# A change to a kernel

A Trainium2 kernel in Tile. Each change is traced through the code before it is run; then its result is given, and at the end why.

## The inputs

From the reference program:

~~~python
D_MODEL = 1024
BATCH = 1
SEQ = 256
DEPTH = 1
HEAD_DIM = 64
N_GROUPS = 4
GROUP_WIDTH = D_MODEL // N_GROUPS
H_FOX = GROUP_WIDTH // HEAD_DIM
H_DIFF = GROUP_WIDTH // HEAD_DIM
DIFF_QK_DIM = HEAD_DIM // 2
H_DSA = GROUP_WIDTH // HEAD_DIM
H_IDX = 4
D_IDX = 64
K_SEL_MAX = 256
CONV_CH = GROUP_WIDTH
CONV_WIDTH = 31
Q_BLOCK = 128
NUM_BUCKETS = 32
MAX_DISTANCE = 128
N_BIAS_HEADS = H_DIFF + H_DSA
N_EXPERTS = 32
TOP_K = 4
D_FF = D_MODEL
SWIGLU_LIMIT = 7.0
SWIGLU_ALPHA = 1.702
FORGET_BIAS_INIT = 4.0
DEEPNORM_ALPHA = (2 * DEPTH) ** 0.25
DEEPNORM_BETA = (8 * DEPTH) ** -0.25
LN_EPS = 1e-5
IN_WIDTHS = (GROUP_WIDTH, GROUP_WIDTH, GROUP_WIDTH, H_FOX,
             GROUP_WIDTH, GROUP_WIDTH, GROUP_WIDTH,
             GROUP_WIDTH, GROUP_WIDTH, GROUP_WIDTH, H_IDX * D_IDX, D_IDX, H_IDX,
             2 * CONV_CH)
N_IN = sum(IN_WIDTHS)
SPLIT_POINTS = tuple(sum(IN_WIDTHS[:i + 1]) for i in range(len(IN_WIDTHS) - 1))
V_SLOTS = (2, 6, 9)
F_SLOT = 3
~~~

The reference program's inputs, by name, type and shape:

~~~text
x: float32 [1, 256, 1024]
rel_bias: float32 [32, 8]
w_in: float32 [1, 1024, 3144]
forget_b: float32 [1, 4]
diff_lambda: float32 [1, 4, 32]
diff_norm_g: float32 [1, 64]
conv_w: float32 [1, 31, 256]
conv_b: float32 [1, 256]
conv_ln_g: float32 [1, 256]
conv_ln_b: float32 [1, 256]
w_out: float32 [1, 1024, 1024]
ln1_g: float32 [1, 1024]
ln1_b: float32 [1, 1024]
router_w: float32 [1, 1024, 32]
router_b: float32 [1, 32]
w_gu: float32 [1, 32, 1024, 2048]
b_gu: float32 [1, 32, 2048]
w_down: float32 [1, 32, 1024, 1024]
b_down: float32 [1, 32, 1024]
ln2_g: float32 [1, 1024]
ln2_b: float32 [1, 1024]
~~~

## The kernel

This version passes the check below. Parts that the changes do not touch are left out, as marked.

~~~python
import math
from contextlib import ExitStack
import numpy as np
import concourse.bass as bass
import concourse.tile as tile
from concourse import mybir
from concourse.bass import ds
import concourse._compat as _compat
def _warn_once_fixed(msg, *args, **kwargs):
    pass
_compat.warn_once_per_call_stack = _warn_once_fixed
_compat.log.warn_once_per_call_stack = _warn_once_fixed
try:
    bass.log.warn_once_per_call_stack = _warn_once_fixed
except Exception:
    pass
F32 = mybir.dt.float32
I32 = mybir.dt.int32
AF = mybir.ActivationFunctionType
OP = mybir.AluOpType
AX = mybir.AxisListType
PSUM = bass.MemoryType.PSUM
PE, DVE, ACT, SP = (mybir.EngineType.PE, mybir.EngineType.DVE, mybir.EngineType.Activation,
                    mybir.EngineType.SP)
L, D, E, SLOTS = 256, 1024, 32, 32
ALPHA = 2 ** 0.25
EPS = 1e-5
LAMBDA_INIT = 0.8 - 0.6 * math.exp(0.0)
NEG = -1e30
BIG = 3e38
RING = 16
SLOT = 2048
_W = (256, 256, 256, 4, 256, 256, 256, 256, 256, 256, 256, 64, 4, 512)
_N = ("fq", "fk", "fv", "ff", "dq", "dk", "dv", "sq", "sk", "sv", "iq", "ik", "iw", "cu")
_OFF = {n: (sum(_W[:i]), w) for i, (n, w) in enumerate(zip(_N, _W))}
CHUNKS = (("iq",), ("ik", "ik", "iw", "ff"), ("cu", 0), ("cu", 1), ("sq",), ("sk",), ("sv",), ("fv",), ("fq",), ("fk",),
          ("dq",), ("dk",), ("dv",))
def _cols(c):
    if len(c) == 2:
        o = _OFF[c[0]][0] + 256 * c[1]
        return [(o, 256)]
    return [_OFF[n] for n in c]
CW = [sum(w for _, w in _cols(c)) for c in CHUNKS]
NWI = len(CHUNKS)
_CONST = [("ident", 128), ("tri", 128), ("ones", 128), ("strict", 128), ("iota", 32), ("causal", 256),
          ("krow", 32), ("kcol", 2), ("sigma", 32), ("rep", 128), ("qmask", 4)]
_PAR = [("fb", 4), ("rb", 32), ("lam", 128), ("dng", 64), ("cw", 62), ("cb", 2), ("clg", 2), ("clb", 2),
        ("g1", 8), ("b1", 8), ("rw", 256)]
PK = {}
_o = 0
for _n, _w in _CONST + _PAR:
    PK[_n] = (_o, _w)
    _o += _w
PKW = _o
_big = list(range(5, 26, 3))
_rest = [p for p in range(4, E) if p not in _big]
SIGMA = list(range(E))
for _k, _p in enumerate(_big + _rest):
    SIGMA[_p] = 4 + _k
NPASS = [min(8, -(-min(L, 4 * L // max(1, _r - 3)) // 32)) if _r >= 4 else 8 for _r in SIGMA]
def _buckets():
    n = np.arange(L)
    nf = np.maximum(n, 1).astype(np.float32)
    large = 16 + (np.log(nf / np.float32(16)) / np.float32(math.log(128 / 16)) * np.float32(16)).astype(np.int32)
    return np.where(n < 16, n, np.minimum(large, 31))
def layout(x, rel_bias, w_in, forget_b, diff_lambda, diff_norm_g, conv_w, conv_b, conv_ln_g, conv_ln_b,
           w_out, ln1_g, ln1_b, router_w, router_b, w_gu, b_gu, w_down, b_down, ln2_g, ln2_b):
    f = np.float32
    A = {}
    A["xt"] = np.ascontiguousarray(x[0].T.reshape(8, 128, L).transpose(1, 0, 2))
    A["xs"] = np.ascontiguousarray(x[0].reshape(2, 128, D).transpose(1, 0, 2))
    for i, c in enumerate(CHUNKS):
        w = np.concatenate([w_in[0][:, o:o + n] for o, n in _cols(c)], axis=1)
        A[f"wi{i}"] = np.ascontiguousarray(w.reshape(8, 128, CW[i]).transpose(1, 0, 2)).reshape(128, 8 * CW[i])
    wo = w_out[0].reshape(4, 2, 128, D)[[2, 3, 0, 1]].transpose(0, 2, 1, 3)
    A["wo"] = np.ascontiguousarray(wo).reshape(4, 128, SLOT)
    we = np.empty((E, 12, 128, SLOT), f)
    we[:, 0:8].reshape(E, 8, 128, 4, 2, 256)[...] = (
        w_gu[0].reshape(E, 8, 128, 4, 256, 2).transpose(0, 1, 2, 3, 5, 4))
    we[:, 8:12].reshape(E, 2, 2, 128, 2, D)[...] = w_down[0].reshape(E, 2, 2, 2, 128, D).transpose(0, 3, 1, 4, 2, 5)
    A["we"] = we
    A["bg"] = np.ascontiguousarray(b_gu[0].reshape(E, 4, 256, 2).transpose(1, 0, 3, 2)).reshape(128, 512)
    A["bd"] = np.concatenate([b_down[0], ln1_g, ln1_b, ln2_g, ln2_b], axis=0)
    i = np.arange(128)
    P = {}
# ... lines 86 to 89 left out
    k = np.arange(L)
    P["causal"] = np.where(k[None] <= i[:, None] + 128, 0.0, NEG).astype(f)
    P["ones"] = np.ones((128, 128), f)
    e = np.arange(E)
    key = np.where(e < 4, 1e5 * (4 - e), -e)
    P["krow"] = np.broadcast_to(key, (128, E))
    P["kcol"] = np.stack([key, e], axis=1)[i % E]
    P["sigma"] = np.broadcast_to(SIGMA, (128, E))
    P["rep"] = (i[:, None] % E == i[None] % E).astype(f)
    P["qmask"] = (i[:, None] // 32 == np.arange(4)[None]).astype(f)
# ... lines 100 to 111 left out
    t5 = rel_bias[_buckets()[np.maximum(dist, 0)]]
    t5 = np.where((dist >= 0)[..., None], t5, f(NEG)).astype(f)
    A["t5"] = np.ascontiguousarray(t5.transpose(0, 2, 1))
    return A
def body(ctx, tc, nc, A, out, dbg=None):
    pk_p = ctx.enter_context(tc.tile_pool(name="pk", bufs=1))
    ring = ctx.enter_context(tc.tile_pool(name="ring", bufs=RING))
    ps = ctx.enter_context(tc.tile_pool(name="ps", bufs=1, space=PSUM))
    ctx.enter_context(tc.manual_schedule())
    V, S, T, G = nc.vector, nc.scalar, nc.tensor, nc.gpsimd
    def dump(name, t):
        if dbg and name in dbg:
            nc.sync.dma_start(dbg[name], t)
    def bank(tag, shape, name=None):
        return ps.tile(shape, F32, name=name or tag, tag=tag)
    srcs = [(A[f"wi{i}"], 8 * CW[i]) for i in range(len(CHUNKS))] + [(A["wo"][c], SLOT) for c in range(4)]
    srcs += [(A["we"][e, c], SLOT) for e in range(2) for c in range(12)][:RING]
    tiles = []
    def prefetch():
        n = len(tiles)
        if n < len(srcs):
            src, w = srcs[n]
            t = ring.tile([128, SLOT], F32, name="w", tag="w")
            nc.sync.dma_start(t[:, :w], src)
            tiles.append(t)
    pk = pk_p.tile([128, PKW], F32, name="pkt")
    def par(n, a=None):
        o, w = PK[n]
        return pk[:, o:o + w]
    ident = par("ident")
    bg = pk_p.tile([128, 512], F32, name="bg")
    rwg = pk_p.tile([128, 8, 32], F32, name="rwg")
    R1 = pk_p.tile([128, 2, 32], F32, name="R1")
    gates = pk_p.tile([128, 2, 32], F32, name="gates")
    fe = ExitStack()
    fp = fe.enter_context(tc.tile_pool(name="fe", bufs=1))
    fw = fe.enter_context(tc.tile_pool(name="few", bufs=2))
    xt = fp.tile([128, 8, L], F32, name="xt", tag="xt")
    nc.scalar.dma_start(xt, A["xt"])
    prefetch()
    nc.scalar.dma_start(pk, A["pk"])
    for _ in range(RING - 1):
        prefetch()
    t5 = fp.tile([128, 8, L], F32, name="t5", tag="t5")
    nc.gpsimd.dma_start(t5, A["t5"])
    nc.gpsimd.dma_start(bg, A["bg"])
    half = pk_p.tile([128, 4], F32, name="half")
    V.memset(half, -0.5)
    def rsqrt(t):
        G.tensor_tensor(t, t, half[:, :t.shape[1]], op=OP.pow)
    def wi(i):
        return tiles[i][:, :8 * CW[i]].rearrange("p (k n) -> p k n", k=8)
    nbank = [0]
    def mbank(shape, name):
        t = bank(f"m{nbank[0] % 4}", shape, name)
        nbank[0] += 1
        return t
    def projT(i, c0, nb, dst, scale=1.0, width=128):
        w = wi(i)
        p = mbank([128, nb, L], "pj")
        for b in range(nb):
            for k in range(8):
                T.matmul(p[:, b], w[:, k, c0 + b * 128:c0 + (b + 1) * 128], xt[:, k], start=k == 0, stop=k == 7)
        if dst is not None:
            S.activation(dst, p, AF.Copy, scale=scale)
        return p
    def projR(i, c0, n, dst):
        w = wi(i)
        for tb in range(2):
            p = mbank([128, n], "pr")
            for k in range(8):
                T.matmul(p, xt[:, k, tb * 128:(tb + 1) * 128], w[:, k, c0:c0 + n], start=k == 0, stop=k == 7)
            S.activation(dst[:, tb], p, AF.Copy)
    iq = fp.tile([128, 2, L], F32, name="iq", tag="iq")
    ik = fp.tile([128, 1, L], F32, name="ik")
    iwf = fp.tile([128, 2, 8], F32, name="iwf")
# ... lines 188 to 192 left out
    iw16 = fp.tile([128, 2, 4], F32, name="iw16")
    V.tensor_scalar(iw16, iwf[:, :, 0:4], 1.0 / 16, None, op0=OP.mult)
    isc = {}
    for qb in (1, 0):
        kl = 128 * (qb + 1)
        R = pk_p.tile([128, 2, 2, L], F32, name="R", tag="z")
        pp = [bank(f"r{2 * (1 - qb) + par_}", [128, 2, L], "is") for par_ in range(2)]
        for h in range(4):
            r = slice(64 * (h % 2), 64 * (h % 2) + 64)
            T.matmul(pp[h % 2][:, h // 2, :kl], iq[r, h // 2, qb * 128:qb * 128 + 128], ik[r, 0, :kl],
                     start=True, stop=True)
        for par_ in range(2):
            S.activation(R[:, par_, :, :kl], pp[par_][:, :, :kl], AF.Relu)
        sc = fp.tile([128, L], F32, name=f"isc{qb}")[:, :kl]
# ... lines 207 to 211 left out
    def topk(qb):
        sc = isc[qb]
        for r in range(8):
            m8 = fw.tile([128, 8], F32, name="m8", tag="m8")
            V.max(m8, sc)
            V.match_replace(sc, m8, sc, -BIG)
        V.tensor_scalar(sc, sc, -2e38, NEG, op0=OP.is_gt, op1=OP.mult)
    topk(0)
    topk(1)
    dbias = [fp.tile([128, 4, 128], F32, name="dbias0"), t5[:, 4:8]]
# ... lines 222 to 225 left out
    cga = fp.tile([128, 2, 30 + L], F32, name="cga", tag="cga")
# ... lines 227 to 230 left out
    sg = fw.tile([128, 2, L], F32, name="sg", tag="s2")
# ... lines 232 to 234 left out
    cv = fp.tile([128, 2, L], F32, name="cv")
# ... lines 236 to 241 left out
    sq = fp.tile([128, 2, L], F32, name="sq", tag="sq")
    sk = fp.tile([128, 2, L], F32, name="sk", tag="sk")
# ... lines 244 to 247 left out
    sfv = fp.tile([128, 2, 512], F32, name="sfv", tag="sfv")
# ... lines 249 to 252 left out
    yT = fp.tile([128, 8, L], F32, name="yT")
    mx = fp.tile([128, 4, 2, 4], F32, name="mx")
    sm = fp.tile([128, 4, 2, 4], F32, name="sm")
    def scores64(q, k, qb, extra=None):
        kl = 128 * (qb + 1)
        pp = [bank(f"r{a}", [128, 2, L], "sc") for a in range(2)]
        for h in range(4):
            r = slice(64 * (h % 2), 64 * (h % 2) + 64)
            T.matmul(pp[h % 2][:, h // 2, :kl], q[r, h // 2, qb * 128:qb * 128 + 128], k[r, h // 2, :kl],
                     start=True, stop=extra is None)
            if extra is not None:
                extra(pp[h % 2][:, h // 2, :kl], h, qb)
        return pp
    def softmax(gi, qb, srcs_, biases, nm):
        kl = 128 * (qb + 1)
        Pt = fw.tile([128, nm, L], F32, name="Pt", tag="Pt")
        m = mx[:, gi, qb]
        s = sm[:, gi, qb]
        for i in range(nm):
            V.tensor_tensor_reduce(Pt[:, i, :kl], srcs_[i], biases[i], 1.0, -BIG, OP.add, OP.max, m[:, i:i + 1])
        V.tensor_scalar(m, m, -1.0, None, op0=OP.mult)
        for i in range(nm):
            S.activation(Pt[:, i, :kl], Pt[:, i, :kl], AF.Exp, bias=m[:, i:i + 1], accum_out=s[:, i:i + 1])
        V.reciprocal(s, s)
        return Pt, s
# ... lines 278 to 290 left out
    def attn64(gi, q, k, v, v0, biasf, y0, extra=None):
        PT = pk_p.tile([128, 4, 3, 128], F32, name="PT", tag="z")
# ... lines 293 to 300 left out
        py = bank("r2", [128, 2, L], "py")
# ... lines 302 to 308 left out
    fq = fp.tile([128, 2, L], F32, name="fq", tag="iq")
    fk = fp.tile([128, 2, L], F32, name="fk")
# ... lines 311 to 314 left out
    lf = fp.tile([128, 2, 4], F32, name="lf")
    nlf = fp.tile([128, 2, 4], F32, name="nlf")
# ... lines 317 to 319 left out
    V.tensor_tensor(lf, lf, nlf, op=OP.min)
    S.activation(lf, lf, AF.Exp)
    S.activation(lf, lf, AF.Ln, bias=1.0)
    V.scalar_tensor_tensor(nlf, nlf, 0.0, lf, op0=OP.max, op1=OP.add)
    tri = par("tri")
    triw = pk[:, PK["tri"][0]:PK["tri"][0] + L]
    def decay(o, h, qb):
        kl = 128 * (qb + 1)
        T.matmul(o, nlf[:, 0, h:h + 1].to_broadcast([128, 128]), triw[:, :kl], start=False, stop=qb == 0)
        if qb:
            T.matmul(o[:, 128:], nlf[:, 1, h:h + 1].to_broadcast([128, 128]), tri, start=False, stop=True)
    attn64(0, fq, fk, sfv, 256, lambda h, qb: par("causal")[:, L - 128 * (qb + 1):], 0, decay)
    dq = fp.tile([128, 2, L], F32, name="dq", tag="sq")
    dk = fp.tile([128, 2, L], F32, name="dk", tag="sk")
    dv = fp.tile([128, 2, 256], F32, name="dv", tag="cga")
# ... lines 335 to 340 left out
    lt = fp.tile([128, 2, 32], F32, name="lt")
    lam4 = par("lam").rearrange("p (a b c) -> p a b c", a=2, b=2)
    V.tensor_tensor(lt, lam4[:, :, 0], lam4[:, :, 1], op=OP.mult)
    ls = fp.tile([128, 2], F32, name="ls")
    V.tensor_reduce(ls, lt, AX.X, OP.add)
    S.activation(ls, ls, AF.Exp)
    nlam = fp.tile([128, 1], F32, name="nlam")
    V.tensor_tensor(nlam, ls[:, 1:2], ls[:, 0:1], op=OP.subtract)
    V.tensor_scalar(nlam, nlam, -LAMBDA_INIT, None, op0=OP.add)
    dng = fp.tile([128, 64], F32, name="dng")
    V.tensor_scalar(dng, par("dng"), 1.0 - LAMBDA_INIT, None, op0=OP.mult)
    PT = pk_p.tile([128, 4, 3, 128], F32, name="PTd", tag="z")
    for qb in (1, 0):
# ... lines 354 to 359 left out
        Pd = fp.tile([128, 4, L], F32, name="Pd", tag="sfv")
# ... lines 361 to 370 left out
        py = bank("r1", [128, 4, 64], "pyd")
# ... lines 372 to 374 left out
        yd = fw.tile([128, 4, 64], F32, name="yd", tag="s2")
        y2 = fw.tile([128, 4, 64], F32, name="y2", tag="s2")
        rs = fw.tile([128, 4], F32, name="rs", tag="rs")
        S.activation(yd, py, AF.Copy)
        V.tensor_tensor(y2, yd, yd, op=OP.mult)
# ... lines 380 to 389 left out
    for tb in range(2):
# ... lines 391 to 393 left out
        st = fw.tile([128, 6], F32, name="st", tag="st")
        mv = fw.tile([128, 2], F32, name="mv", tag="mv")
# ... lines 396 to 399 left out
        cz = fw.tile([128, 2, 128], F32, name="cz", tag="cz")
# ... lines 401 to 403 left out
    for b in range(2):
        cs = fw.tile([128, L], F32, name="cs", tag="s2")
        cl = fw.tile([128, L], F32, name="cl", tag="s2")
        src = pz[:, b].rearrange("p a b -> p (a b)")
        S.activation(cl, src, AF.Identity, bias=par("clb")[:, b:b + 1], scale=par("clg")[:, b:b + 1])
        S.activation(cs, src, AF.Sigmoid, bias=par("clb")[:, b:b + 1], scale=par("clg")[:, b:b + 1])
        V.tensor_tensor(yT[:, 6 + b], cl, cs, op=OP.mult)
    dump("yT", yT)
    xs = fp.tile([128, 2, D], F32, name="xs", tag="xt")
# ... lines 413 to 415 left out
    for tb in range(2):
# ... lines 417 to 423 left out
    V.tensor_tensor(rwg, par("rw").rearrange("p (k e) -> p k e", k=8),
                    par("g1")[:, :, None].to_broadcast([128, 8, 32]), op=OP.mult)
    def layernorm_stats(v, tb):
        st = fw2.tile([128, 2, 6], F32, name="lst", tag="lst")
        mv = fw2.tile([128, 2], F32, name="lmv", tag="lmv")
        for n in range(2):
            V.bn_stats(st[:, n], v[:, n * 512:n * 512 + 512])
        V.bn_aggr(mv, st)
        V.tensor_scalar(mv[:, 1:2], mv[:, 1:2], EPS, None, op0=OP.add)
        rsqrt(mv[:, 1:2])
        return mv
    fw2 = pk_p
    z = pk_p.tile([128, 2, D], F32, name="z", tag="z")
    zT = fp.tile([128, 8, L], F32, name="zT", tag="t5")
    pl = [bank("r0", [128, 32], "pl0"), bank("r1", [128, 32], "pl1")]
    rw = par("rw").rearrange("p (k e) -> p k e", k=8)
    for tb in range(2):
        for k in range(8):
            T.matmul(pl[tb], par("b1")[:, k:k + 1].to_broadcast([128, 128]), rw[:, k], start=k == 0, stop=False)
    for tb in range(2):
        for n in range(2):
            V.scalar_tensor_tensor(z[:, tb, n * 512:n * 512 + 512], xs[:, tb, n * 512:n * 512 + 512], ALPHA,
                                   mix[tb][n], op0=OP.mult, op1=OP.add)
        mv = layernorm_stats(z[:, tb], tb)
        V.tensor_scalar(z[:, tb], z[:, tb], mv[:, 0:1], mv[:, 1:2], op0=OP.subtract, op1=OP.mult)
        for g in range(2):
            p = bank(f"r{2 + g}", [128, 4, 128], "zt")
            for a in range(4):
                k = 4 * g + a
                T.transpose(p[:, a], z[:, tb, k * 128:k * 128 + 128], ident)
            S.activation(zT[:, 4 * g:4 * g + 4, tb * 128:tb * 128 + 128], p, AF.Copy)
        for k in range(8):
            T.matmul(pl[tb], zT[:, k, tb * 128:tb * 128 + 128], rwg[:, k], start=False, stop=k == 7)
    lg = fp.tile([128, 2, 36], F32, name="lg")
    lr = fp.tile([128, 2, 36], F32, name="lr")
    m8 = fp.tile([128, 2, 8], F32, name="rm8")
    m4 = fp.tile([128, 2, 8], F32, name="rm4")
    sel = pk_p.tile([128, 2, 32], F32, name="sel")
    gs = fp.tile([128, 2], F32, name="gs")
    nm = fp.tile([128, 2], F32, name="nm")
    V.memset(lg[:, :, 32:], BIG)
    V.memset(m4[:, :, 4:], BIG)
    for tb in range(2):
        V.tensor_tensor(lg[:, tb, :32], pl[tb], par("rb"), op=OP.add)
        V.max(m8[:, tb], lg[:, tb, :32])
        V.tensor_copy(m4[:, tb, :4], m8[:, tb, :4])
        V.match_replace(lr[:, tb], m4[:, tb], lg[:, tb], -BIG)
        V.tensor_scalar(sel[:, tb], lr[:, tb, :32], -2e38, None, op0=OP.is_lt)
        V.tensor_scalar(nm[:, tb:tb + 1], m8[:, tb, 0:1], -1.0, None, op0=OP.mult)
        S.activation(gates[:, tb], lg[:, tb, :32], AF.Exp, bias=nm[:, tb:tb + 1])
    V.tensor_tensor(gates, gates, sel, op=OP.mult)
    V.tensor_reduce(gs, gates, AX.X, OP.add)
    V.reciprocal(gs, gs)
    V.tensor_tensor(gates, gates, gs[:, :, None].to_broadcast([128, 2, 32]), op=OP.mult)
    pr = [bank("r2", [128, 32], "pr0"), bank("r3", [128, 32], "pr1")]
    T.matmul(pr[0], par("strict"), sel[:, 0], start=True, stop=True)
    T.matmul(pr[1], par("ones"), sel[:, 0], start=True, stop=False)
    T.matmul(pr[1], par("strict"), sel[:, 1], start=False, stop=True)
    for tb in range(2):
        V.scalar_tensor_tensor(R1[:, tb], pr[tb], 1.0, sel[:, tb], op0=OP.add, op1=OP.mult)
    dump("z", z)
    dump("R1", R1)
    dump("gates", gates)
    fe.close()
    mo = ctx.enter_context(tc.tile_pool(name="mo", bufs=1))
    mw = ctx.enter_context(tc.tile_pool(name="mw", bufs=2))
    iota = par("iota")
    gT = mo.tile([32, L], F32, name="gT")
    bd = mo.tile([36, D], F32, name="bd")
    nc.gpsimd.dma_start(bd, A["bd"])
    acc = [[bank(f"m{2 * tb + n}", [128, 512], "acc") for n in range(2)] for tb in range(2)]
    sel_q = mo.tile([128, 4, E], F32, name="sel_q")
    Rp = mo.tile([128, 2, E], F32, name="Rp")
    gp = mo.tile([128, 2, E], F32, name="gp")
    cnt = mo.tile([1, E], I32, name="cnt")
    eid = mo.tile([1, E], I32, name="eid")
    R1T = mo.tile([32, L], F32, name="R1T")
    def order():
        kr = mo.tile([32, E], F32, name="kr")
        kc = mo.tile([32, 3], F32, name="kc")
        perm = mo.tile([32, E], F32, name="perm")
        pr_ = bank("r0", [32, E], "kr")
        pc_ = bank("r1", [32, 1], "kc")
        for tb in range(2):
            T.matmul(pr_, par("ones")[:, 0:32], sel[:, tb], start=tb == 0, stop=tb == 1)
        for tb in range(2):
            T.matmul(pc_, sel[:, tb], par("ones")[:, 0:1], start=tb == 0, stop=tb == 1)
        V.scalar_tensor_tensor(kr, pr_, 32.0, par("krow")[0:32], op0=OP.mult, op1=OP.add)
        V.tensor_copy(kc[:, 1:2], pc_)
        V.scalar_tensor_tensor(kc[:, 0:1], kc[:, 1:2], 32.0, par("kcol")[0:32, 0:1], op0=OP.mult, op1=OP.add)
        V.tensor_scalar(perm, kr, kc[:, 0:1], None, op0=OP.is_gt)
        V.tensor_reduce(kc[:, 2:3], perm, AX.X, OP.add)
        V.tensor_scalar(perm, par("sigma")[0:32], kc[:, 2:3], None, op0=OP.is_equal)
        for t, col, tag in ((cnt, kc[:, 1:2], "r0"), (eid, par("kcol")[0:32, 1:2], "r1")):
            p = bank(tag, [1, E], "ord")
            T.matmul(p, col, perm, start=True, stop=True)
            V.tensor_copy(t, p)
        p = bank("r0", [128, E], "sq")
        T.matmul(p, par("rep")[0:32], perm, start=True, stop=True)
        V.tensor_tensor(sel_q, p[:, None].to_broadcast([128, 4, E]),
                        par("qmask")[:, :, None].to_broadcast([128, 4, E]), op=OP.mult)
        for src, tT, dst in ((R1, R1T, Rp), (gates, gT, gp)):
            p = bank("r2", [32, L], "oT")
            for tb in range(2):
                T.transpose(p[:, tb * 128:tb * 128 + 128], src[:, tb], ident)
            S.activation(tT, p, AF.Copy)
            p = bank("r3", [128, 2, E], "oP")
            for tb in range(2):
                T.matmul(p[:, tb], tT[:, tb * 128:tb * 128 + 128], perm, start=True, stop=True)
            V.tensor_copy(dst, p)
    def gather(P, XG, k0, nk, tag):
        p = bank(tag, [128, nk, XG.shape[2]], "ga")
        for a in range(nk):
            k = k0 + a
            for tb in range(2):
                T.matmul(p[:, a], z[:, tb, k * 128:k * 128 + 128], P[:, tb], start=tb == 0, stop=tb == 1)
        for a in range(nk):
            k = k0 + a
            V.tensor_scalar(XG[:, k], p[:, a], par("g1")[:, k:k + 1], par("b1")[:, k:k + 1], op0=OP.mult, op1=OP.add)
    def up(gu, e, wt, xg):
        for q in range(4):
            T.matmul(gu[32 * q:32 * q + 32], sel_q[:, q, e:e + 1].to_broadcast([128, SLOTS]), bg,
                     start=True, stop=False, skip_group_check=True)
        for k in range(8):
            w = wt[k].rearrange("p (q n) -> p q n", q=4)
            for q in range(4):
                T.matmul(gu[32 * q:32 * q + 32], xg(k), w[:, q], start=False, stop=k == 7, skip_group_check=True)
    def act(gu, h):
        gc = mo.tile([128, 256], F32, name="gc", tag="gc")
        sg = mo.tile([128, 256], F32, name="sg", tag="sgm")
        V.tensor_scalar(gc, gu[:, 0:256], 7.0, None, op0=OP.min)
        S.activation(sg, gc, AF.Sigmoid, scale=1.702)
        V.tensor_scalar(h, gu[:, 256:512], 7.0, -7.0, op0=OP.min, op1=OP.max)
        V.scalar_tensor_tensor(h, h, 1.0, gc, op0=OP.add, op1=OP.mult)
        V.tensor_tensor(h, h, sg, op=OP.mult)
    def h_trans(h, hT):
        p = bank("r2", [128, 2, 128], "ht")
        for j in range(2):
            T.transpose(p[:, j], h[:, j * 128:j * 128 + 128], ident)
        S.activation(hT, p, AF.Copy)
    def down(wt, hT, rot):
        y = bank("r3", [128, 256], "y")
        for j in range(2):
            for q in range(4):
                w = wt[8 + 2 * j + q // 2].rearrange("p (c n) -> p c n", c=2)[:, q % 2]
                for n in range(4):
                    o = 32 * ((n + rot) % 4)
                    T.matmul(y[o:o + 32], hT[:, j, 32 * q:32 * q + 32], w[:, n * 256:n * 256 + 256],
                             start=(j == 0 and q == 0), stop=(j == 1 and q == 3), skip_group_check=True)
        return y
    NQ = E // 4
    XGs, PGs = {}, {}
    def start_quad(i):
        e0 = 4 * i
        XGs[i] = mw.tile([128, 8, 4 * SLOTS], F32, name="XG", tag="XG")
        P = mo.tile([128, 2, 4, SLOTS], F32, name="P", tag="P")
        PG = mw.tile([128, 2, 2, 4, SLOTS], F32, name="PG", tag="PG")
        for tb in range(2):
            V.tensor_tensor(P[:, tb], iota[:, None, :].to_broadcast([128, 4, SLOTS]),
                            Rp[:, tb, e0:e0 + 4, None].to_broadcast([128, 4, SLOTS]), op=OP.is_equal)
        for tb in range(2):
            for a in range(2):
                V.tensor_tensor(PG[:, tb, a], P[:, tb], gp[:, tb, e0:e0 + 4, None].to_broadcast([128, 4, SLOTS]),
                                op=OP.mult)
        PGs[i] = PG.rearrange("p t r a b -> p t (r a b)")
        return P.rearrange("p t a b -> p t (a b)")
    def pg_trans(PG, pgT, n0):
        p = bank("r2", [128, 4, 128], "pgt")
        for a in range(2):
            s = 32 * ((4 - n0 - a) % 4)
            for tb in range(2):
                T.transpose(p[:, 2 * a + tb], PG[:, tb, s:s + 128], ident)
        S.activation(pgT[:, 2 * n0:2 * n0 + 4], p, AF.Copy)
    def scatter(pgT, ys, stop):
        for tb in range(2):
            for n in range(4):
                T.matmul(acc[tb][n // 2][:, n % 2 * 256:n % 2 * 256 + 256], pgT[:, 2 * n + tb], ys[:, n],
                         start=False, stop=stop, skip_group_check=True)
    order()
    Pn = start_quad(0)
    for k in range(0, 8, 4):
        gather(Pn, XGs[0], k, 4, f"r{2 + k // 4}")
    ys = mo.tile([128, 4, 256], F32, name="ys")
    V.memset(ys, 0.0)
    def open_acc():
        for tb in range(2):
            for n in range(2):
                T.matmul(acc[tb][n], gT[:, tb * 128:tb * 128 + 128], bd[0:32, n * 512:n * 512 + 512], start=True,
                         stop=False, skip_group_check=True)
    def rows(j, tags):
        ps_ = []
        for n in range(2):
            p = bank(tags[n], [128, 512], "rw")
            T.matmul(p, ident[0:36, 32 + j:33 + j].to_broadcast([36, 128]), bd[:, n * 512:n * 512 + 512],
                     start=True, stop=True)
            ps_.append(p)
        return ps_
    def residual(ax):
        t = mw.tile([128, 8, 4 * SLOTS], F32, name="XG", tag="XG").rearrange("p a b -> p (a b)")
        for j in range(2):
            for n, p in enumerate(rows(j, ("r2", "r3"))):
                S.activation(t[:, n * 512:n * 512 + 512], p, AF.Copy, scale=ALPHA)
            for tb in range(2):
                G.tensor_tensor(ax[:, tb], ax[:, tb] if j else z[:, tb], t, op=OP.add if j else OP.mult)
    NX = L // SLOTS - 1
    XGx = mo.tile([128, 8, 4 * SLOTS], F32, name="XGx")
    hTx = [mo.tile([128, 2, 128], F32, name=f"hTx{p}") for p in range(NX)]
    Px = mo.tile([128, 2, 4, SLOTS], F32, name="Px")
    PGx = mo.tile([128, 2, 2, 4, SLOTS], F32, name="PGx")
    pgTx = mo.tile([128, 8, 128], F32, name="pgTx")
    hx = [mo.tile([128, 256], F32, name=f"hx{p}") for p in range(2)]
    ysx = mo.tile([128, 4, 256], F32, name="ysx")
    G.memset(ysx, 0.0)
    def more(n, p):
        return tc.If(n > p * SLOTS, preferred_fallthrough_block=False)
    def one_hot_x(e, p):
        for tb in range(2):
            for a in range(4):
                V.tensor_scalar(Px[:, tb, a], iota, float((p + a) * SLOTS), Rp[:, tb, e:e + 1], op0=OP.add,
                                op1=OP.is_equal)
    def extra_up(e, wt, n, np_, p=1):
        with more(n, p) as c:
            if p % 4 == 1:
                one_hot_x(e, p)
                for k in range(0, 8, 4):
                    gather(Px.rearrange("p t a b -> p t (a b)"), XGx, k, 4, f"r{2 + k // 4}")
            a = SLOTS * ((p - 1) % 4)
            gu = bank(f"r{p % 2}", [128, 512], "gu")
            up(gu, e, wt, lambda k: XGx[:, k, a:a + SLOTS])
            if p > 1:
                h_trans(hx[(p - 1) % 2], hTx[p - 2])
            act(gu, hx[p % 2])
            if p + 1 < np_:
                extra_up(e, wt, n, np_, p + 1)
            else:
                h_trans(hx[p % 2], hTx[p - 1])
        if p > 1:
            with c.Else():
                h_trans(hx[(p - 1) % 2], hTx[p - 2])
    def extra_down(e, wt, n, np_, p=1):
        with more(n, p):
            if p % 4 == 1:
                one_hot_x(e, p)
                for tb in range(2):
                    V.tensor_scalar(PGx[:, tb], Px[:, tb, None].to_broadcast([128, 2, 4, SLOTS]),
                                    gp[:, tb, e:e + 1], None, op0=OP.mult)
            y = down(wt, hTx[p - 1], p - 1)
            for c in range(4):
                o = 32 * ((c + p - 1) % 4)
                S.activation(ysx[o:o + 32, c], y[o:o + 32], AF.Copy)
            if p + 1 < np_ and p % 4:
                extra_down(e, wt, n, np_, p + 1)
            if p % 4 == 1:
                for n0 in (0, 2):
                    pg_trans(PGx.rearrange("p t r a b -> p t (r a b)"), pgTx, n0)
                scatter(pgTx, ysx, False)
                if p + 4 < np_:
                    extra_down(e, wt, n, np_, p + 4)
    def load(e):
        n = nc.values_load(cnt[:, e:e + 1], engines=(PE, DVE, ACT, SP), min_val=0, max_val=L)
        if e == 0:
            return n, tiles[NWI + 4:NWI + 16]
        wt = tiles[NWI + 16:]
        if e == 1:
            for c in range(len(wt), 12):
                t = ring.tile([128, SLOT], F32, name="w", tag="w")
                nc.sync.dma_start(t, A["we"][1, c])
                wt.append(t)
            return n, wt
        x = nc.values_load(eid[:, e:e + 1], engines=(SP,), min_val=0, max_val=E - 1)
        wt = []
        with tc.If(n > 0, preferred_fallthrough_block=True):
            for c in range(12):
                t = ring.tile([128, SLOT], F32, name="w", tag="w")
                nc.sync.dma_start(t, A["we"][ds(x, 1), c].rearrange("o p n -> p (o n)"))
                wt.append(t)
        return n, wt
    open_acc()
    pgT = None
    nxt = load(0)
    for e in range(E):
        i, j = divmod(e, 4)
        n, wt = nxt
        with tc.If(n > 0, preferred_fallthrough_block=True):
            gu = bank("r0", [128, 512], "gu")
            up(gu, e, wt, lambda k: XGs[i][:, k, SLOTS * j:SLOTS * j + SLOTS])
            h = mw.tile([128, 256], F32, name="h", tag="h")
            act(gu, h)
            extra_up(e, wt, n, NPASS[e])
            hT = mw.tile([128, 2, 128], F32, name="hT", tag="hT")
            h_trans(h, hT)
            y = down(wt, hT, j)
            for c in range(4):
                o = 32 * ((c + j) % 4)
                S.activation(ys[o:o + 32, c], y[o:o + 32], AF.Copy)
            extra_down(e, wt, n, NPASS[e])
        if e + 1 < E:
            nxt = load(e + 1)
        if j == 0:
            if i + 1 < NQ:
                Pn = start_quad(i + 1)
            pgT = mo.tile([128, 8, 128], F32, name="pgT", tag="pgT")
        if j in (1, 2):
            pg_trans(PGs[i], pgT, 2 * j - 2)
        if i + 1 < NQ:
            gather(Pn, XGs[i + 1], 2 * j, 2, "r1")
        if j == 3 and i + 1 < NQ:
            scatter(pgT, ys, False)
        if e == E - 2:
            ax = ring.tile([128, SLOT], F32, name="ax", tag="w").rearrange("p (t d) -> p t d", t=2)
            residual(ax)
    scatter(pgT, ys, True)
    g2 = rows(2, ("r0", "r1"))
    b2 = rows(3, ("r2", "r3"))
    o = z
    def finish(tb):
        hs = [slice(n * 512, n * 512 + 512) for n in range(2)]
        for n in range(2):
            V.tensor_tensor(ax[:, tb, hs[n]], ax[:, tb, hs[n]], acc[tb][n], op=OP.add)
        mv = layernorm_stats(ax[:, tb], tb)
        for n in range(2):
            V.scalar_tensor_tensor(o[:, tb, hs[n]], ax[:, tb, hs[n]], mv[:, 0:1], g2[n], op0=OP.subtract, op1=OP.mult)
            V.scalar_tensor_tensor(o[:, tb, hs[n]], o[:, tb, hs[n]], mv[:, 1:2], b2[n], op0=OP.mult, op1=OP.add)
        nc.sync.dma_start(out[0, tb * 128:tb * 128 + 128], o[:, tb])
    for tb in range(2):
        finish(tb)
_OUTS = [((1, L, D), "float32")]
def kernel(**inputs):
    import concourse.bacc as _bacc
    import concourse.tile as _tile
    from concourse.bass_utils import run_bass_kernel_spmd as _run
    arrays = layout(**{n: np.asarray(a) for n, a in inputs.items()})
    nc = _bacc.Bacc("TRN2", target_bir_lowering=False, num_devices=1)
    A = {}
    feed = {}
    for n, a in arrays.items():
        feed[f"in_{n}_dram"] = a
        A[n] = nc.dram_tensor(f"in_{n}_dram", a.shape, mybir.dt.from_np(a.dtype), kind="ExternalInput").ap()
    out = nc.dram_tensor("out_0_dram", _OUTS[0][0], F32, kind="ExternalOutput").ap()
    with _tile.TileContext(nc) as tc:
        with ExitStack() as ctx:
            body(ctx, tc, nc, A, out)
    r = _run(nc, [feed], core_ids=[0])
    return r.results[0]["out_0_dram"]
~~~

## The check

Each version is built for the chip and then run in the instruction-level simulator with its race detector on. The run must end, and the outputs must be finite and agree with the reference within bounds. A version can fail by a data race, a semaphore race, a deadlock, NaN or inf, wrong values, a read of memory that it has not written, or a refusal by the build. The simulator fills memory that was never written with NaN and refuses most reads of bytes that still belong to an earlier tile. Tile gives a tile its slot at its first write; tiles of one tag take their slots in the order in which the code first writes them, while other ready work may be reordered; a deadlock over slots is found when the kernel is built.

## Change 1, to the kernel above

~~~diff
--- before.py
+++ after.py
@@ -52,12 +52,12 @@
     PK[_n] = (_o, _w)
     _o += _w
 PKW = _o
-_big = list(range(5, 26, 3))
-_rest = [p for p in range(4, E) if p not in _big]
-SIGMA = list(range(E))
+_big = list(range(3, 25, 3))
+_rest = [p for p in range(1, E) if p not in _big]
+SIGMA = [0] * E
 for _k, _p in enumerate(_big + _rest):
-    SIGMA[_p] = 4 + _k
-NPASS = [min(8, -(-min(L, 4 * L // max(1, _r - 3)) // 32)) if _r >= 4 else 8 for _r in SIGMA]
+    SIGMA[_p] = 1 + _k
+NPASS = [-(-min(L, 4 * L // max(1, _r)) // 32) for _r in SIGMA]
 def _buckets():
     n = np.arange(L)
     nf = np.maximum(n, 1).astype(np.float32)
@@ -91,7 +91,7 @@
     P["causal"] = np.where(k[None] <= i[:, None] + 128, 0.0, NEG).astype(f)
     P["ones"] = np.ones((128, 128), f)
     e = np.arange(E)
-    key = np.where(e < 4, 1e5 * (4 - e), -e)
+    key = np.where(e < 1, 1e5, -e)
     P["krow"] = np.broadcast_to(key, (128, E))
     P["kcol"] = np.stack([key, e], axis=1)[i % E]
     P["sigma"] = np.broadcast_to(SIGMA, (128, E))
@@ -125,7 +125,7 @@
     def bank(tag, shape, name=None):
         return ps.tile(shape, F32, name=name or tag, tag=tag)
     srcs = [(A[f"wi{i}"], 8 * CW[i]) for i in range(len(CHUNKS))] + [(A["wo"][c], SLOT) for c in range(4)]
-    srcs += [(A["we"][e, c], SLOT) for e in range(2) for c in range(12)][:RING]
+    srcs += [(A["we"][0, c], SLOT) for c in range(12)]
     tiles = []
     def prefetch():
         n = len(tiles)
@@ -491,7 +491,8 @@
     gT = mo.tile([32, L], F32, name="gT")
     bd = mo.tile([36, D], F32, name="bd")
     nc.gpsimd.dma_start(bd, A["bd"])
-    acc = [[bank(f"m{2 * tb + n}", [128, 512], "acc") for n in range(2)] for tb in range(2)]
+    acc = mo.tile([128, 2, D], F32, name="acc")
+    G.memset(acc, 0.0)
     sel_q = mo.tile([128, 4, E], F32, name="sel_q")
     Rp = mo.tile([128, 2, E], F32, name="Rp")
     gp = mo.tile([128, 2, E], F32, name="gp")
@@ -540,11 +541,12 @@
         for a in range(nk):
             k = k0 + a
             V.tensor_scalar(XG[:, k], p[:, a], par("g1")[:, k:k + 1], par("b1")[:, k:k + 1], op0=OP.mult, op1=OP.add)
-    def up(gu, e, wt, xg):
+    def bias(gu, e):
         for q in range(4):
             T.matmul(gu[32 * q:32 * q + 32], sel_q[:, q, e:e + 1].to_broadcast([128, SLOTS]), bg,
                      start=True, stop=False, skip_group_check=True)
-        for k in range(8):
+    def up(gu, wt, xg, ks):
+        for k in ks:
             w = wt[k].rearrange("p (q n) -> p q n", q=4)
             for q in range(4):
                 T.matmul(gu[32 * q:32 * q + 32], xg(k), w[:, q], start=False, stop=k == 7, skip_group_check=True)
@@ -556,13 +558,13 @@
         V.tensor_scalar(h, gu[:, 256:512], 7.0, -7.0, op0=OP.min, op1=OP.max)
         V.scalar_tensor_tensor(h, h, 1.0, gc, op0=OP.add, op1=OP.mult)
         V.tensor_tensor(h, h, sg, op=OP.mult)
-    def h_trans(h, hT):
-        p = bank("r2", [128, 2, 128], "ht")
+    def h_trans(h, hT, tag):
+        p = bank(tag, [128, 2, 128], "ht")
         for j in range(2):
             T.transpose(p[:, j], h[:, j * 128:j * 128 + 128], ident)
         S.activation(hT, p, AF.Copy)
-    def down(wt, hT, rot):
-        y = bank("r3", [128, 256], "y")
+    def down(wt, hT, rot, tag):
+        y = bank(tag, [128, 256], "y")
         for j in range(2):
             for q in range(4):
                 w = wt[8 + 2 * j + q // 2].rearrange("p (c n) -> p c n", c=2)[:, q % 2]
@@ -588,28 +590,27 @@
         PGs[i] = PG.rearrange("p t r a b -> p t (r a b)")
         return P.rearrange("p t a b -> p t (a b)")
     def pg_trans(PG, pgT, n0):
-        p = bank("r2", [128, 4, 128], "pgt")
+        p = bank("r1", [128, 4, 128], "pgt")
         for a in range(2):
             s = 32 * ((4 - n0 - a) % 4)
             for tb in range(2):
                 T.transpose(p[:, 2 * a + tb], PG[:, tb, s:s + 128], ident)
         S.activation(pgT[:, 2 * n0:2 * n0 + 4], p, AF.Copy)
-    def scatter(pgT, ys, stop):
+    def scatter(pgT, ys):
         for tb in range(2):
-            for n in range(4):
-                T.matmul(acc[tb][n // 2][:, n % 2 * 256:n % 2 * 256 + 256], pgT[:, 2 * n + tb], ys[:, n],
-                         start=False, stop=stop, skip_group_check=True)
+            for m in range(2):
+                p = bank(f"m{2 * tb + m}", [128, 512], "sc")
+                for n in range(2):
+                    T.matmul(p[:, n * 256:n * 256 + 256], pgT[:, 2 * (2 * m + n) + tb], ys[:, 2 * m + n],
+                             start=True, stop=True)
+                o = acc[:, tb, m * 512:m * 512 + 512]
+                V.tensor_tensor(o, o, p, op=OP.add)
     order()
     Pn = start_quad(0)
     for k in range(0, 8, 4):
         gather(Pn, XGs[0], k, 4, f"r{2 + k // 4}")
     ys = mo.tile([128, 4, 256], F32, name="ys")
     V.memset(ys, 0.0)
-    def open_acc():
-        for tb in range(2):
-            for n in range(2):
-                T.matmul(acc[tb][n], gT[:, tb * 128:tb * 128 + 128], bd[0:32, n * 512:n * 512 + 512], start=True,
-                         stop=False, skip_group_check=True)
     def rows(j, tags):
         ps_ = []
         for n in range(2):
@@ -618,78 +619,96 @@
                      start=True, stop=True)
             ps_.append(p)
         return ps_
-    def residual(ax):
-        t = mw.tile([128, 8, 4 * SLOTS], F32, name="XG", tag="XG").rearrange("p a b -> p (a b)")
+    def residual():
+        t = ring.tile([128, SLOT], F32, name="rs", tag="w").rearrange("p (t d) -> p t d", t=2)
+        zg = XGx[1].rearrange("p a b -> p (a b)")
         for j in range(2):
-            for n, p in enumerate(rows(j, ("r2", "r3"))):
-                S.activation(t[:, n * 512:n * 512 + 512], p, AF.Copy, scale=ALPHA)
-            for tb in range(2):
-                G.tensor_tensor(ax[:, tb], ax[:, tb] if j else z[:, tb], t, op=OP.add if j else OP.mult)
-    NX = L // SLOTS - 1
-    XGx = mo.tile([128, 8, 4 * SLOTS], F32, name="XGx")
-    hTx = [mo.tile([128, 2, 128], F32, name=f"hTx{p}") for p in range(NX)]
+            for n, p in enumerate(rows(j, ("m0", "m1"))):
+                S.activation(t[:, j, n * 512:n * 512 + 512], p, AF.Copy, scale=ALPHA)
+        for tb in range(2):
+            G.tensor_tensor(acc[:, tb], acc[:, tb], t[:, 1], op=OP.add)
+            G.tensor_tensor(zg, z[:, tb], t[:, 0], op=OP.mult)
+            G.tensor_tensor(acc[:, tb], acc[:, tb], zg, op=OP.add)
+            for n in range(2):
+                p = bank(f"m{2 + n}", [128, 512], "gb")
+                T.matmul(p, gT[:, tb * 128:tb * 128 + 128], bd[0:32, n * 512:n * 512 + 512], start=True, stop=True)
+                o = acc[:, tb, n * 512:n * 512 + 512]
+                V.tensor_tensor(o, o, p, op=OP.add)
+    GU = ("r0", "m0", "m1", "m2", "m3", "r1", "r2", "r3")
+    XGx = [mo.tile([128, 8, 4 * SLOTS], F32, name=f"XGx{b}") for b in range(2)]
+    hs = [mo.tile([128, 256], F32, name=f"h{p}") for p in range(2)]
+    hTs = [mo.tile([128, 2, 128], F32, name=f"hT{p}") for p in range(8)]
     Px = mo.tile([128, 2, 4, SLOTS], F32, name="Px")
     PGx = mo.tile([128, 2, 2, 4, SLOTS], F32, name="PGx")
-    pgTx = mo.tile([128, 8, 128], F32, name="pgTx")
-    hx = [mo.tile([128, 256], F32, name=f"hx{p}") for p in range(2)]
-    ysx = mo.tile([128, 4, 256], F32, name="ysx")
+    pgTx = XGx[0]
+    ysx = XGx[1].rearrange("p (n a) b -> p n (a b)", n=4)
     G.memset(ysx, 0.0)
     def more(n, p):
-        return tc.If(n > p * SLOTS, preferred_fallthrough_block=False)
+        return tc.If(n > p * SLOTS, preferred_fallthrough_block=p == 0)
     def one_hot_x(e, p):
         for tb in range(2):
             for a in range(4):
                 V.tensor_scalar(Px[:, tb, a], iota, float((p + a) * SLOTS), Rp[:, tb, e:e + 1], op0=OP.add,
                                 op1=OP.is_equal)
-    def extra_up(e, wt, n, np_, p=1):
-        with more(n, p) as c:
-            if p % 4 == 1:
-                one_hot_x(e, p)
-                for k in range(0, 8, 4):
-                    gather(Px.rearrange("p t a b -> p t (a b)"), XGx, k, 4, f"r{2 + k // 4}")
-            a = SLOTS * ((p - 1) % 4)
-            gu = bank(f"r{p % 2}", [128, 512], "gu")
-            up(gu, e, wt, lambda k: XGx[:, k, a:a + SLOTS])
-            if p > 1:
-                h_trans(hx[(p - 1) % 2], hTx[p - 2])
-            act(gu, hx[p % 2])
-            if p + 1 < np_:
-                extra_up(e, wt, n, np_, p + 1)
-            else:
-                h_trans(hx[p % 2], hTx[p - 1])
-        if p > 1:
+    def gather_x(e, n, np_, p):
+        with more(n, p):
+            one_hot_x(e, p)
+            for k in range(0, 8, 4):
+                gather(Px.rearrange("p t a b -> p t (a b)"), XGx[p // 4], k, 4, f"r{2 + k // 4}")
+            if p + 4 < np_:
+                gather_x(e, n, np_, p + 4)
+    def xg_of(e, p):
+        if p == 0:
+            return lambda k: XGs[e // 4][:, k, SLOTS * (e % 4):SLOTS * (e % 4) + SLOTS]
+        a = SLOTS * ((p - 1) % 4)
+        return lambda k: XGx[(p - 1) // 4][:, k, a:a + SLOTS]
+    def up_lo(e, wt, n, np_, gus, p=0):
+        gu = bank(GU[p], [128, 512], "gu")
+        gus.append(gu)
+        bias(gu, e)
+        up(gu, wt, xg_of(e, p), range(4))
+        if p + 1 < np_:
+            with more(n, p + 1):
+                up_lo(e, wt, n, np_, gus, p + 1)
+    def up_hi(e, wt, n, np_, gus, p=0):
+        up(gus[p], wt, xg_of(e, p), range(4, 8))
+        if p:
+            h_trans(hs[(p - 1) % 2], hTs[p - 1], GU[p - 1])
+        act(gus[p], hs[p % 2])
+        if p + 1 < np_:
+            with more(n, p + 1) as c:
+                up_hi(e, wt, n, np_, gus, p + 1)
             with c.Else():
-                h_trans(hx[(p - 1) % 2], hTx[p - 2])
-    def extra_down(e, wt, n, np_, p=1):
-        with more(n, p):
-            if p % 4 == 1:
-                one_hot_x(e, p)
-                for tb in range(2):
-                    V.tensor_scalar(PGx[:, tb], Px[:, tb, None].to_broadcast([128, 2, 4, SLOTS]),
-                                    gp[:, tb, e:e + 1], None, op0=OP.mult)
-            y = down(wt, hTx[p - 1], p - 1)
-            for c in range(4):
-                o = 32 * ((c + p - 1) % 4)
-                S.activation(ysx[o:o + 32, c], y[o:o + 32], AF.Copy)
-            if p + 1 < np_ and p % 4:
-                extra_down(e, wt, n, np_, p + 1)
-            if p % 4 == 1:
-                for n0 in (0, 2):
-                    pg_trans(PGx.rearrange("p t r a b -> p t (r a b)"), pgTx, n0)
-                scatter(pgTx, ysx, False)
-                if p + 4 < np_:
-                    extra_down(e, wt, n, np_, p + 4)
+                h_trans(hs[p % 2], hTs[p], GU[p])
+        else:
+            h_trans(hs[p % 2], hTs[p], GU[p])
+    def down_all(e, wt, n, np_, p=0):
+        rot = (p - 1) % 4 if p else e % 4
+        y = down(wt, hTs[p], rot, GU[p] if p else "r3")
+        ys_ = ysx if p else ys
+        for c in range(4):
+            o = 32 * ((c + rot) % 4)
+            S.activation(ys_[o:o + 32, c], y[o:o + 32], AF.Copy)
+        if p % 4 == 1:
+            one_hot_x(e, p)
+            for tb in range(2):
+                V.tensor_scalar(PGx[:, tb], Px[:, tb, None].to_broadcast([128, 2, 4, SLOTS]),
+                                gp[:, tb, e:e + 1], None, op0=OP.mult)
+        if p + 1 < np_ and p % 4:
+            with more(n, p + 1):
+                down_all(e, wt, n, np_, p + 1)
+        if p % 4 == 1:
+            for n0 in (0, 2):
+                pg_trans(PGx.rearrange("p t r a b -> p t (r a b)"), pgTx, n0)
+            scatter(pgTx, ysx)
+        if p % 4 < 2 and p + 4 - 3 * (p == 0) < np_:
+            q = p + 4 if p else 1
+            with more(n, q):
+                down_all(e, wt, n, np_, q)
     def load(e):
         n = nc.values_load(cnt[:, e:e + 1], engines=(PE, DVE, ACT, SP), min_val=0, max_val=L)
         if e == 0:
             return n, tiles[NWI + 4:NWI + 16]
-        wt = tiles[NWI + 16:]
-        if e == 1:
-            for c in range(len(wt), 12):
-                t = ring.tile([128, SLOT], F32, name="w", tag="w")
-                nc.sync.dma_start(t, A["we"][1, c])
-                wt.append(t)
-            return n, wt
         x = nc.values_load(eid[:, e:e + 1], engines=(SP,), min_val=0, max_val=E - 1)
         wt = []
         with tc.If(n > 0, preferred_fallthrough_block=True):
@@ -698,25 +717,21 @@
                 nc.sync.dma_start(t, A["we"][ds(x, 1), c].rearrange("o p n -> p (o n)"))
                 wt.append(t)
         return n, wt
-    open_acc()
     pgT = None
     nxt = load(0)
     for e in range(E):
         i, j = divmod(e, 4)
         n, wt = nxt
-        with tc.If(n > 0, preferred_fallthrough_block=True):
-            gu = bank("r0", [128, 512], "gu")
-            up(gu, e, wt, lambda k: XGs[i][:, k, SLOTS * j:SLOTS * j + SLOTS])
-            h = mw.tile([128, 256], F32, name="h", tag="h")
-            act(gu, h)
-            extra_up(e, wt, n, NPASS[e])
-            hT = mw.tile([128, 2, 128], F32, name="hT", tag="hT")
-            h_trans(h, hT)
-            y = down(wt, hT, j)
-            for c in range(4):
-                o = 32 * ((c + j) % 4)
-                S.activation(ys[o:o + 32, c], y[o:o + 32], AF.Copy)
-            extra_down(e, wt, n, NPASS[e])
+        np_ = NPASS[e]
+        gus = []
+        with more(n, 0):
+            if np_ > 1:
+                gather_x(e, n, np_, 1)
+            up_lo(e, wt, n, np_, gus)
+        with more(n, 0):
+            up_hi(e, wt, n, np_, gus)
+        with more(n, 0):
+            down_all(e, wt, n, np_)
         if e + 1 < E:
             nxt = load(e + 1)
         if j == 0:
@@ -726,24 +741,20 @@
         if j in (1, 2):
             pg_trans(PGs[i], pgT, 2 * j - 2)
         if i + 1 < NQ:
-            gather(Pn, XGs[i + 1], 2 * j, 2, "r1")
-        if j == 3 and i + 1 < NQ:
-            scatter(pgT, ys, False)
-        if e == E - 2:
-            ax = ring.tile([128, SLOT], F32, name="ax", tag="w").rearrange("p (t d) -> p t d", t=2)
-            residual(ax)
-    scatter(pgT, ys, True)
+            gather(Pn, XGs[i + 1], 2 * j, 2, "r2")
+        if j == 3:
+            scatter(pgT, ys)
+        if e == 1:
+            residual()
     g2 = rows(2, ("r0", "r1"))
     b2 = rows(3, ("r2", "r3"))
     o = z
     def finish(tb):
-        hs = [slice(n * 512, n * 512 + 512) for n in range(2)]
+        cs = [slice(n * 512, n * 512 + 512) for n in range(2)]
+        mv = layernorm_stats(acc[:, tb], tb)
         for n in range(2):
-            V.tensor_tensor(ax[:, tb, hs[n]], ax[:, tb, hs[n]], acc[tb][n], op=OP.add)
-        mv = layernorm_stats(ax[:, tb], tb)
-        for n in range(2):
-            V.scalar_tensor_tensor(o[:, tb, hs[n]], ax[:, tb, hs[n]], mv[:, 0:1], g2[n], op0=OP.subtract, op1=OP.mult)
-            V.scalar_tensor_tensor(o[:, tb, hs[n]], o[:, tb, hs[n]], mv[:, 1:2], b2[n], op0=OP.mult, op1=OP.add)
+            V.scalar_tensor_tensor(o[:, tb, cs[n]], acc[:, tb, cs[n]], mv[:, 0:1], g2[n], op0=OP.subtract, op1=OP.mult)
+            V.scalar_tensor_tensor(o[:, tb, cs[n]], o[:, tb, cs[n]], mv[:, 1:2], b2[n], op0=OP.mult, op1=OP.add)
         nc.sync.dma_start(out[0, tb * 128:tb * 128 + 128], o[:, tb])
     for tb in range(2):
         finish(tb)
~~~

### Trace

1. The hunks, in order.
- `SIGMA`, `NPASS`, `key`: only expert 0 is pinned; pass counts are recomputed.
- `srcs`: prefetches expert 0 only.
- `acc`: from four PSUM banks `m0..m3` to an SBUF tile [128,2,1024] with a GpSimd memset.
- `bias` is split from `up`; `h_trans` and `down` take a tag; `pg_trans` moves to `r1`.
- `scatter`: closed matmuls in `m0..m3`, DVE add into `acc`. `open_acc` is removed.
- `residual`: ring tile `rs`, scratch `zg` = `XGx[1]`.
- `GU`: eight banks; two `XGx`, `hs`, `hTs`; `pgTx` and `ysx` alias `XGx[0]` and `XGx[1]`.
- `gather_x`, `up_lo`, `up_hi`, `down_all` replace the `extra_*` functions; the `e == 1` branch of `load` is gone.
- Main loop: three If blocks per expert; `finish` reads `acc`.

2. Ordering. `_big` = 3,6,...,24 is 8 positions and `_rest` 23, so ranks 1..31 are each used once and `SIGMA[0]` = 0. Expert 0's key 1e5 exceeds 32·256 = 8192, so its rank is 0 and it matches `tiles[17:29]` (NWI = 13, `srcs` has 29 entries). An expert of rank r has at most 1024/r tokens. NPASS is 8 for r ≤ 4, 7 for r = 5 (204), 6 for r = 6, 2 for r = 31 (33). The maximum of 8 fits `GU` and `hTs`. Position 1 now loads by `eid`, which matches its sorted rank 9.

3. SBUF growth in `mo` and `mw`, per partition. Added: `acc` 8192 B, a second `XGx` 4096, one more `hT` 1024. Removed: `pgTx` 4096, `ysx` 4096, `mw` tags `h` and `hT` 2·1024 each. Net: 13312 − 12288 = +1024 B. The growth is small.

4. PSUM slots, bufs=1 per tag, expert 0 with np_ = 8. `gather_x` takes and frees `r2`, `r3` before `up_lo`. `up_lo` writes gus[0..7] into r0, m0..m3, r1, r2, r3. Does `h_trans(..., GU[p-1])` need a slot still held? At p = 1 it asks for r0; gus[0] was last read by `act` at p = 0, which comes earlier in the code. At p = 7 it asks for r2 after `act(gus[6])`, and the closing call asks for r3 after `act(gus[7])`. In the Else arm, `h_trans(hs[p % 2], hTs[p], GU[p])` follows `act(gus[p])`. No request precedes the holder's last read in program order.

5. New pattern: gus[p] is first written inside p nested Ifs of the first block and read inside nested Ifs of the second. Both test `n > p * SLOTS` on the same `n`, so on the machine a read runs only where the write ran. How the builder releases a tile across conditional blocks stays an open build risk, not a finding.

6. Accumulation across blocks. `bias` has `start=True` per quadrant, k = 0..3 follow, and k = 4..7 come in the next block with `stop=k == 7`. The Trainium skill, PSUM — Partial Sum Buffer, states that a first matmul clears the written-bits of its bank over the quadrants it writes only. Each `gu` owns a whole bank, and nothing else writes it between the blocks, so the sum survives. In `scatter`, n = 1's `start=True` clears the bits of columns 0:256 but not the data, and nothing accumulates there later. `V.tensor_tensor(o, o, p)` has one PSUM input, which is legal.

7. `down_all` recursion. p = 0 goes to q = 1 (0+4−3 = 1). p = 1 nests 2, 3, 4; at p = 4, `p % 4` is 0, so there is no nesting, but the last test reads `p % 4 < 2 and p + 4 - 3 * (p == 0) < np_`: 8 < 8 is false. For np_ ≤ 8 it never fires. p = 1 then scatters and goes to q = 5, which nests 6, 7. `y` in `GU[5]` = r1 is copied out before `pg_trans` asks for r1. Every pass runs once.

8. The alias `ysx` = `XGx[1]`. With passes p = 1 only (33..64 tokens), the copies write `ysx[32c:32c+32, c]`, and `scatter` reads all 128 partitions of `ys[:, 2m+n]`. What sits in the other three quadrants? At first the `G.memset(ysx, 0.0)`; later gathered activations (p = 5), earlier `y` values, or `zg` from `residual`. All are finite. They meet `pgTx` rows for unused passes, whose one-hot columns match a rank above n and so are zero; 0 × finite = 0. Bytes are written under the name `XGx1`, so no unwritten or foreign read arises.

9. Does p = 1's copy into `ysx` destroy gathered input for passes 5..7? `up_hi` finishes all reads of `XGx[1]` in the second block, and `down_all` is the third. Likewise `pgTx` overwrites `XGx[0]` after its last `up`; both `pg_trans` calls fill all 8 slices before `scatter`. The next expert re-gathers under `more(n, 1)` and `more(n, 5)`, the same tests that guard its reads. `XGx[p // 4]` for p = 1, 5 gives 0, 1, matching `(p - 1) // 4`.

10. Rank offset. `R1` = (prefix+1)·sel, so unselected tokens carry 0. `one_hot_x` compares iota + (p+a)·32 with it, and `start_quad` compares iota alone; passes tile the ranks without gap as before. The definition of iota is left out.

11. `ys` for a skipped expert (n = 0): stale or memset zeros, times zero gates. Unchanged logic, finite by the `V.memset(ys, 0.0)`.

12. Ring, 16 slots. After e = 1, `load(2)` takes 12 tiles, then `residual` takes `rs` as the 13th. Expert 1's tiles were last read in its third block, earlier in the code, so 13 ≤ 16 are live. `rs` is last read by the GpSimd ops in `residual`, which need no later slot. `load(3)` comes after expert 2's blocks. No cycle.

13. `residual` values: `acc` += α·b1 row, += z·α·g1 row, += gT·bd. `t[:, 0]` is g1 (row 32), `t[:, 1]` is b1 (row 33). `zg` and `z[:, tb]` are both [128,1024]. All GpSimd operands are SBUF, each core on its own partitions; the write and read of `zg` are tracked on one tile. `m0..m3` are free between experts, since every holder's last read lies earlier. `acc` is zeroed before expert 0's first `scatter`.

14. `gather(..., "r2")` and `pg_trans` in r1 take fresh tiles after the blocks. `scatter` at j == 3 now covers i = 7, replacing the removed final call. `z` is overwritten in `finish` after its last gather. The name `hs` is no longer shadowed.

15. Weighing. No step shows a certain fault. The riskiest new access is `scatter(pgTx, ysx)` on aliased bytes, closed by `G.memset(ysx, 0.0)` and the zero one-hot rows. The open risk is step 5: with all eight banks held across separate If blocks, a slot deadlock or refusal at build is possible, but no printed line forces it. The forecast is a pass.

Verdict before the run: it passes the check (chance of passing: 62 in 100).

### Result

The version deadlocked.

~~~text
DeadlockException: Deadlock detected!
Tile ht_1488 (needed by I-1471, BassTileConditionalBlock from kernel.py::679) is waiting for a slot of tag 'r0' of pool 'ps' (bufs=1); all of that tag's slots are held by gu_1272.
If the tiles on a line above must be live at the same time, raise bufs= for their tag or give some of them another tag.
  line 774, in kernel: with _tile.TileContext(nc) as tc:
~~~

## Trying a fix

Conditional block I-1471 needs ht_1488, which waits for tag r0 of pool ps; gu_1272 holds that tag's only slot. `up_lo` writes gus[0] in r0 in the first If, and `up_hi` reads it in the second. Tile schedules an If as one unit, so the release of a tile that came from outside has to follow the whole second If. The `h_trans(..., GU[p - 1])` nested in that If asks for r0 before the release: each waits for the other. The tag argument added to `h_trans` sets it off, although `act(gus[p])` precedes it. All eight GU tags have the same slip, the Else and closing calls too. With eight banks held, another tag cannot help; the transpose has to write the `gu` tile already held.

~~~diff
--- before.py
+++ after.py
@@ -559,6 +559,6 @@
         V.scalar_tensor_tensor(h, h, 1.0, gc, op0=OP.add, op1=OP.mult)
         V.tensor_tensor(h, h, sg, op=OP.mult)
-    def h_trans(h, hT, tag):
-        p = bank(tag, [128, 2, 128], "ht")
+    def h_trans(h, hT, gu):
+        p = gu[:, 0:256].rearrange("p (j n) -> p j n", j=2)
         for j in range(2):
             T.transpose(p[:, j], h[:, j * 128:j * 128 + 128], ident)
@@ -674,5 +674,5 @@
         up(gus[p], wt, xg_of(e, p), range(4, 8))
         if p:
-            h_trans(hs[(p - 1) % 2], hTs[p - 1], GU[p - 1])
+            h_trans(hs[(p - 1) % 2], hTs[p - 1], gus[p - 1])
         act(gus[p], hs[p % 2])
         if p + 1 < np_:
@@ -680,7 +680,7 @@
                 up_hi(e, wt, n, np_, gus, p + 1)
             with c.Else():
-                h_trans(hs[p % 2], hTs[p], GU[p])
+                h_trans(hs[p % 2], hTs[p], gus[p])
         else:
-            h_trans(hs[p % 2], hTs[p], GU[p])
+            h_trans(hs[p % 2], hTs[p], gus[p])
     def down_all(e, wt, n, np_, p=0):
         rot = (p - 1) % 4 if p else e % 4
~~~

The second If now takes no PSUM slot, so the release of each gu may follow it. The transposes overwrite columns 0:256 only after `act` has read both halves and the k = 7 matmuls have closed the sums; Tile tracks that on one tile. No space is added. The third If takes its tags after the release, and its nested requests follow reads in the enclosing block. Remaining risk: an SBUF total or a race that the deadlock hid. Chance of passing: 77 in 100.

The patched version passed the check.

The run confirms that the slot cycle is gone and that no second fault lay behind it for this check; the patched version was not run on a chip. It does not test the Else and closing calls apart from the nested one. The patch cures the fault and keeps the change's three blocks per expert. It gives up only the separate `ht` tile, which was meant for the same bank; no other printed place needs mending.

## Why change 1 failed

The deciding rule comes from the message and from Tile's scheduling of an If block as one unit: a tile written outside a block and used inside it keeps its slot until that block ends. A request for the same tag inside the block, nested arms included, can then never be met with bufs=1.

Before the change, `gu` and `ht` had different tags, `r0` or `r1` against `r2`. Each `gu` was also written and last read at one level of one If, so the nested pass that took `r0` again came after a release inside that block.

On a chip. The build stops while the instructions are being ordered, so no program exists and nothing reaches a chip.

The trace in hindsight. Step 4 went wrong in what it drew from a true sentence: "No request precedes the holder's last read in program order." The order is as it says, but step 4 took it to settle when `r0` is free.

Step 5 named the place, how a tile is released across conditional blocks, but left it as an open risk without joining it to step 4. Step 15's "no printed line forces it" is false: `gus` is filled in the first `with more(n, 0):`, and the `h_trans` calls under the second request its tags again. The count of eight held banks is not needed for the deadlock; one tag suffices. It matters only for the repair, since with eight passes no bank is left for another tag.

To carry over. When a tile first written outside an If block is used inside it, check at least that the tiles so carried, together with the new tiles of the same tag that are live at once inside the block, nested arms included, number no more than `bufs`. The last read in program order does not free the slot inside that block.
